# A change to a kernel

A Trainium2 kernel in Tile. Each change is traced through the code before it is run; then its result is given, and at the end why.

## The inputs

From the reference program:

~~~python
D_MODEL = 1024
BATCH = 1
SEQ = 256
DEPTH = 2
D_MIX = D_MODEL
GLA_HEADS = 4
GLA_DK = 64
GLA_DV = 128
GLA_QK = GLA_HEADS * GLA_DK
GLA_WIDTH = GLA_HEADS * GLA_DV
GLA_LOWRANK = 16
GLA_TAU = 16.0
GLA_CHUNK = 64
SSD_HEADS = 8
SSD_HEADDIM = 64
SSD_WIDTH = SSD_HEADS * SSD_HEADDIM
SSD_GROUPS = 2
SSD_STATE = 64
SSD_BC = SSD_GROUPS * SSD_STATE
SSD_CONV = 4
SSD_CONV_DIM = SSD_WIDTH + 2 * SSD_BC
SSD_CHUNK = 128
D_FF = 3584
N_EXPERTS = 8
TOP_K = 2
EPS = 1e-6
IN_SIZES = (GLA_QK, GLA_QK, GLA_WIDTH, GLA_WIDTH, GLA_LOWRANK,
            SSD_WIDTH, SSD_WIDTH, SSD_BC, SSD_BC, SSD_HEADS)
IN_SPLITS = [int(s) for s in np.cumsum(IN_SIZES)[:-1]]
D_IN_PROJ = int(sum(IN_SIZES))
kernel_name = "hybrid_gla_ssd_adaln_moe_trunk"
~~~

The reference program's inputs, by name, type and shape:

~~~text
x: float32 [1, 256, 1024]
c: float32 [1, 1024]
ada_w: float32 [2, 1024, 6144]
ada_b: float32 [2, 6144]
norm1_w: float32 [2, 1024]
w_in: float32 [2, 1024, 2840]
gla_a_w: float32 [2, 16, 256]
gla_a_b: float32 [2, 256]
gla_norm_w: float32 [2, 128]
conv_w: float32 [2, 4, 768]
conv_b: float32 [2, 768]
dt_bias: float32 [2, 8]
a_log: float32 [2, 8]
d_skip: float32 [2, 8]
ssd_norm_w: float32 [2, 512]
w_out: float32 [2, 1024, 1024]
norm2_w: float32 [2, 1024]
ffn_w_gate: float32 [1, 1024, 3584]
ffn_w_up: float32 [1, 1024, 3584]
ffn_w_down: float32 [1, 3584, 1024]
router_w: float32 [1, 1024, 8]
moe_w_gate: float32 [1, 8, 1024, 3584]
moe_w_up: float32 [1, 8, 1024, 3584]
moe_w_down: float32 [1, 8, 3584, 1024]
final_norm_w: float32 [1024]
~~~

## The kernel

This version passes the check below. Parts that the changes do not touch are left out, as marked.

~~~python
from collections import deque
from contextlib import ExitStack
import concourse.bass as bass
import concourse.tile as tile
from concourse import mybir
from concourse._compat import with_exitstack
F = mybir.dt.float32
R = mybir.dt.float32r
BF = mybir.dt.bfloat16
I32 = mybir.dt.int32
U32 = mybir.dt.uint32
AF = mybir.ActivationFunctionType
OP = mybir.AluOpType
AX = mybir.AxisListType
P = 128
D = 1024
DK = D // P
NL = 2
FF = 3584
FC = 512
NFC = FF // FC
# ... lines 22 to 28 stand in the diff
@with_exitstack
def trunk(ctx: ExitStack, tc: tile.TileContext, a: dict, out: bass.AP):
    nc = tc.nc
    pe, dve, act, pool, sp = nc.tensor, nc.vector, nc.scalar, nc.gpsimd, nc.sync
    const = ctx.enter_context(tc.tile_pool(name="const", bufs=1))
    wpool = ctx.enter_context(tc.tile_pool(name="wpool", bufs=NH))
    main = ctx.enter_context(tc.tile_pool(name="main", bufs=1))
    psum = ctx.enter_context(tc.tile_pool(name="psum", bufs=1, space=bass.MemoryType.PSUM))
    ctx.enter_context(tc.manual_schedule())
    uid = [0]
    def nm(s):
        uid[0] += 1
        return f"{s}_{uid[0]}"
    def ps_mm():
        return psum.tile([P, 512], F, name=nm("mm"), tag="mm", bufs=3)
    def ps_t():
        return psum.tile([P, 512], F, name=nm("pt"), tag="t", bufs=1)
    turn = [0]
    def ps_y(tag):
        return psum.tile([P, 512], F, name=nm("y"), tag=f"y{tag}", bufs=2)
    def ps_pair():
        turn[0] ^= 1
        return [ps_y(turn[0]), ps_y(turn[0])]
# ... lines 52 to 66 stand in the diff
            if kind == "bar":
                continue
            if kind == "ada":
                l, j, k = what
                view = a["ada_w"][l, k * 256:(k + 1) * 256, j * D:(j + 1) * D].rearrange("(k p) n -> p k n", p=P)
            elif kind == "adah":
                l, j, hf, k = what
                c0 = j * D + hf * 512
# ... lines 75 to 85 stand in the diff
            raws[i] = r
            n += 1
    def split_half(r, shape, i):
        n = shape[0] // 2
        src = r[:, i * n:(i + 1) * n]
        h = wpool.tile([P, n] + shape[1:], R, name=nm("wh"), tag="wh", bufs=NH)
        act.activation(h, src, AF.Copy)
        lo = wpool.tile([P, n] + shape[1:], R, name=nm("wl"), tag="wl", bufs=NH)
        dve.tensor_tensor(lo, src, h.bitcast(F), op=OP.subtract)
        return i * n, n, h, lo
    def fill(limit=99):
        while limit and state["out"] < NH and state["next"] < len(plan):
            i = state["next"]
            kind, what, shape = plan[i]
            if kind == "bar":
                return
            r = raws[i]
            if kind == "w":
                if state["part"] is None:
                    ready.append(split_half(r, shape, 0))
                    state["part"] = 1
                    state["out"] += 1
                    limit -= 1
                    continue
                ready.append(split_half(r, shape, 1))
                state["part"] = None
                state["out"] += 1
                limit -= 1
            elif kind == "ada":
# ... lines 115 to 117 left out
            state["next"] += 1
            del raws[i]
            pump()
    def pass_bar():
        assert plan[state["next"]][0] == "bar"
        state["next"] += 1
        pump()
# ... lines 125 to 127 left out
    def w_done(n=1):
        state["out"] -= n
        if later:
            later.popleft()()
        if not state["hold"]:
            fill()
    first = main.tile([P, 512], F, name="first", tag="rt", bufs=2)
    prow, brow, c_rows, jp = first[:102, 0:P], first[:96, P:256], first[:DK, 256:384], first[:, 384:512].bitcast(I32)
    sp.dma_start(c_rows, a["c"].rearrange("b (k p) -> (b k) p", p=P))
    x = main.tile([P, 2, D], F, name="x")
# ... lines 138 to 149 left out
    rw = const.tile([P, DK, NE], F, name="rw")
    sw = const.tile([P, NL, DK, 24], F, name="sw")
# ... lines 152 to 161 left out
    for i, name in enumerate(("dt_bias", "a_log", "d_skip")):
        pool.dma_start(dtb[:, i], dram(a[name], 0, [[0, P], [8, NL], [1, 8]]))
# ... lines 164 to 166 left out
    s_col = const.tile([P, DK], F, name="s_col")
    negA = const.tile([P, NL, 8], F, name="negA")
    pcol = const.tile([P, 102], F, name="pcol")
    bcol = const.tile([P, 2, 6, DK], F, name="bcol")
    mods = const.tile([P, NL, 6, DK], F, name="mods")
    msum = const.tile([P, NL, 6, DK], F, name="msum")
    pt = ps_t()
    pe.transpose(pt[:, :DK], c_rows, ident[:DK, :DK])
    act.activation(s_col, pt[:, :DK], AF.Silu)
    tri = const.tile([P, P], F, name="tri")
    dve.tensor_scalar(tri, jp, 0.0, None, op0=OP.is_ge)
    btri = const.tile([P, P], F, name="btri")
    dve.tensor_scalar(btri, jp, 0.0, 1.0 / 16.0, op0=OP.is_ge, op1=OP.mult)
    dve.memset(btri[0:64, 64:128], 0.0)
    bmask = btri.bitcast(I32)
    def pc(base, l, per, k):
        i = base + l * per + k
        return pcol[:, i:i + 1]
    def make_cols():
        p = ps_t()
        pe.transpose(p[:, :102], prow, ident[:102, :102])
        pe.transpose(p[:, 128:224], brow, ident[:96, :96])
# ... lines 189 to 194 stand in the diff
        else:
            dve.scalar_tensor_tensor(acc, w, s_col[:, k:k + 1], acc, op0=OP.mult, op1=OP.add)
    def ada_cols(l, j, hf):
        ks = slice(4 * hf, 4 * hf + 4)
        p = ps_t()
        for k in range(4):
            pe.transpose(p[:, k * P:(k + 1) * P], wide[l, j][:, hf, k * P:(k + 1) * P], ident)
        junk = main.tile([P, 512], F, name=nm("rt"), tag="rt", bufs=2)
        for k in range(4):
            act.activation(junk[:, k * P:(k + 1) * P], p[:, k * P:(k + 1) * P], AF.Copy,
                           accum_out=msum[:, l, j, 4 * hf + k:4 * hf + k + 1])
        dve.tensor_tensor(mods[:, l, j, ks], msum[:, l, j, ks], bcol[:, l, j, ks], op=OP.add)
    def ada_half_sum(l, j, hf, i, r):
        if j:
            if i == 0:
                wide[l, j, hf] = ps_y(0)
            acc = wide[l, j, hf][:1]
            for kk in range(4):
                k = 4 * i + kk
# ... lines 214 to 220 stand in the diff
        ks = slice(4 * hf, 4 * hf + 4)
        row = main.tile([P, 512], F, name=nm("rt"), tag="rt", bufs=2)
        act.activation(row[0:1], wide[l, 1, hf][:1], AF.Copy)
        p = ps_y(0)
        for k in range(4):
            pe.transpose(p[:, 256 + k:257 + k], row[0:1, k * P:(k + 1) * P], ident[:1, :1])
        dve.tensor_tensor(mods[:, l, 1, ks], p[:, 256:260], bcol[:, l, 1, ks], op=OP.add)
        p = ps_t()
        for k in range(4):
            pe.transpose(p[:, k * P:(k + 1) * P], wide[l, 0][:, hf, k * P:(k + 1) * P], ident)
        dve.tensor_reduce(msum[:, l, 0, ks], p.rearrange("p (k n) -> p k n", k=4), axis=AX.X, op=OP.add)
        dve.tensor_tensor(mods[:, l, 0, ks], msum[:, l, 0, ks], bcol[:, l, 0, ks], op=OP.add)
# ... lines 233 to 239 stand in the diff
        if i == 3:
            sums.append(6 * l + j)
            later.extend([lambda: None] * 4)
            later.append(lambda: ada_cols(l, j, 0))
            later.append(lambda: (ada_cols(l, j, 1), sums.popleft()))
    def ada_need(l, j):
        while sums and sums[0] <= 6 * l + j:
            later.popleft()()
    def mm3(ps, xh, xl, wh, wl, start, stop):
        pe.matmul(ps, xh, wh, start=start, stop=False)
        pe.matmul(ps, xl, wh, start=False, stop=False)
        pe.matmul(ps, xh, wl, start=False, stop=stop)
    def row_bcast(col):
        row = main.tile([P, D], F, name=nm("row"), tag="row", bufs=1)
        for hf in range(2):
# ... lines 255 to 261 left out
    def rstd(ss, n, width):
        r = main.tile([P, n], F, name=nm("rs"), tag="rs", bufs=4)
# ... lines 264 to 266 left out
    def row_stats(t):
        work = main.tile([P, 640], F, name=nm("xn"), tag="xn", bufs=2)
        ss = main.tile([P, 2], F, name=nm("ss"), tag="ss", bufs=2)
        def sq(hf):
            act.activation(work[:, P:], x[:, t, hf * 512:(hf + 1) * 512], AF.Square, accum_out=ss[:, hf:hf + 1])
        def finish():
            r = main.tile([P, 1], F, name=nm("rs"), tag="rs", bufs=4)
            dve.tensor_scalar(r, ss[:, 0:1], 1.0 / D, EPS, op0=OP.mult, op1=OP.add)
            dve.scalar_tensor_tensor(r, ss[:, 1:2], 1.0 / D, r, op0=OP.mult, op1=OP.add)
# ... lines 276 to 281 left out
    def residual(y, row, t, hf):
        hs = slice(hf * 512, (hf + 1) * 512)
        tmp = main.tile([P, 512], F, name=nm("rt"), tag="rt", bufs=2)
        dve.tensor_tensor(tmp, y[hf], row[:, hs], op=OP.mult)
        dve.tensor_tensor(x[:, t, hs], x[:, t, hs], tmp, op=OP.add)
    def scaled(eng, tmp, src, scale, shift):
        for k in range(len(scale)):
            if eng is act and shift is None:
                act.activation(tmp[:, k], src[:, k], AF.Copy, scale=scale[k])
            elif eng is act:
                act.activation(tmp[:, k], src[:, k], AF.Identity, scale=scale[k], bias=shift[k])
            elif shift is None:
# ... lines 294 to 296 left out
    def split_tmp(src, scale):
        return main.tile([P, len(scale), src.shape[-1]], F, name=nm("sct"), tag="rt", bufs=2)
# ... lines 299 to 302 left out
        dve.tensor_tensor(dst_l, tmp, dst_h.bitcast(F), op=OP.subtract)
# ... lines 304 to 312 left out
    def new_hT():
        h = main.tile([P, DK, 256], R, name=nm("hTh"), tag="hTh")
        lo = main.tile([P, DK, 256], R, name=nm("hTl"), tag="hTl")
        return h, lo
    def norm_cols(l, base, jsc, hf):
        am = main.tile([P, 4], F, name=nm("amh"), tag="amh", bufs=2)
# ... lines 319 to 337 left out
    def down_part(ys, t, xT, part, first, last, hfs=(0, 1)):
        k, wh, wl = part
        for hf in hfs:
            hs = slice(hf * 512, (hf + 1) * 512)
            mm3(ys[t][hf], xT[0][:, k, halves_of(t)], xT[1][:, k, halves_of(t)], wh[:, 0, hs], wl[:, 0, hs],
                first, last)
    def last_parts(k0s):
        parts = []
        for k0 in k0s:
            for _ in range(2):
                k, n, wh, wl = w_next()
                parts.append((k0 + k, wh, wl))
        return parts
    def handoff(ys, row, xT, k0s, norm, t0_work):
        l, base, jsc, jsh = norm
        parts = last_parts(k0s)
        state["hold"] = True
        sq0, fin0, diag0 = row_stats(0)
        sq1, fin1, diag1 = row_stats(1)
        for hf in range(2):
            for i, part in enumerate(parts):
                down_part(ys, 0, xT, part, False, i == 3, (hf,))
# ... lines 360 to 362 left out
        for i, part in enumerate(parts):
            down_part(ys, 1, xT, part, False, i == 3, (0,))
        residual(ys[1], row, 1, 0)
        sq1(0)
        for i, part in enumerate(parts):
            down_part(ys, 1, xT, part, False, i == 3, (1,))
# ... lines 369 to 373 left out
            if i == 0:
                while later:
# ... lines 376 to 387 left out
        state["hold"] = False
        pvs = []
        t0_work(hT, lambda: pvs.extend(norm_T(1, hf, dg1, q) for hf, q in enumerate(ps_pair())))
        norm_split(pvs, hT, 1, ams, sh)
        return hT
    am = const.tile([P, DK], F, name="am")
    rwa = const.tile([P, DK, NE], F, name="rwa")
    cst = const.tile([P, NE], F, name="cst")
    def router_consts():
        dve.scalar_tensor_tensor(am, mods[:, 1, 4], 1.0, pcol[:, 24:32], op0=OP.add, op1=OP.mult)
        dve.tensor_tensor(rwa, rw, am[:, :, None].to_broadcast([P, DK, NE]), op=OP.mult)
        p = ps_t()
        for k in range(DK):
            pe.matmul(p[:, :NE], mods[:, 1, 3, k:k + 1].to_broadcast([P, P]), rw[:, k], start=k == 0, stop=k == 7)
        dve.tensor_copy(cst, p[:, :NE])
    def wview(l, c0, c1, k0, k1):
        return a["w_in"][l, k0 * P:k1 * P, c0:c1].rearrange("(k p) n -> p k n", p=P)
    def tok_part(ps, hT, t, part, base=0):
        k0, n, wh, wl = part
# ... lines 407 to 411 left out
    def col_part(pss, hT, part, base=0, shared=False):
        k0, n, wh, wl = part
# ... lines 414 to 419 left out
    def first_t0(pss, held):
        def go(hT, mid):
            pss.extend([ps_mm(), ps_mm()])
            for i in range(4):
                if i == 3:
                    mid()
                part = w_next()
                held.append(part)
                tok_part(pss[0], hT, 0, part, 4 * (i // 2))
        return go
    def first_rest(pss, held, hT):
        for i, part in enumerate(held):
            tok_part(pss[1], hT, 1, part, 4 * (i // 2))
            w_done()
    def mixer(l, mp, hT, pz, held):
        swh = mp.tile([P, DK, 24], R, name=nm("swh"), tag="swh")
        swl = mp.tile([P, DK, 24], R, name=nm("swl"), tag="swl")
# ... lines 437 to 443 left out
        if l == 0:
            hT = new_hT()
            for i in range(2):
                pv = []
                for ps in (ps_mm, ps_t if i else ps_mm):
# ... lines 449 to 455 left out
                    pv.append(p)
                am = norm_cols(0, 0, 1, i)
                args = []
                for j in range(2):
                    k0 = 4 * i + 2 * j
                    args.append((hT[0][:, k0:k0 + 2], hT[1][:, k0:k0 + 2], pv[j],
# ... lines 462 to 464 left out
                if i == 0:
                    pz.extend([ps_mm(), ps_mm()])
                pass_bar()
                for _ in range(2):
                    part = w_next()
                    for t in range(2):
                        tok_part(pz[t], hT, t, part, 4 * i)
# ... lines 472 to 475 left out
                    small_split()
                    shared_part(px, 0)
        else:
            small_split()
            first_rest(pz, held, hT)
            px = ps_pair()
        psw = ps_t()
        for k in range(DK):
            mm3(psw[:24, :256], swh[:, k], swl[:, k], hT[0][:, k], hT[1][:, k], k == 0, k == 7)
        alrT = mp.tile([25, 256], F, name=nm("alrT"), tag="gm", bufs=1)
        pool.memset(alrT, 1.0)
        sz = mp.tile([P, 2, 512], F, name=nm("sz"), tag="sz")
# ... lines 488 to 496 stand in the diff
        att = []
        for t in range(2):
            z_t = mp.tile([P, 4, P], F, name=nm("attm"), tag=f"attm{t}")
            pool.memset(z_t, 0.0)
            att.append(z_t)
        ktt = mp.tile([P, 3, 256], F, name=nm("ktt"), tag="ktt")
        pool.memset(ktt, 0.0)
        s_pad = []
        for c in range(3):
            z_t = mp.tile([P, 4, P], F, name=nm("spad"), tag=f"spad{c}")
            pool.memset(z_t, 0.0)
            s_pad.append(z_t)
        s_ssd = mp.tile([P, 512], F, name=nm("sssd"), tag="sssd")
        pool.memset(s_ssd, 0.0)
        if l:
            shared_part(px, 0)
            shared_part(px, 0)
        shared_part(px, 4)
        p = ps_t()
        for t in range(2):
            pe.transpose(p[:, t * 32:t * 32 + 24], alrT[0:24, halves_of(t)], ident[:24, :24])
        dtt = mp.tile([P, 2, 8], F, name=nm("dtt"), tag="dtt")
        dve.tensor_tensor(dtt, p[:, :64].rearrange("p (t n) -> p t n", t=2)[:, :, 16:24],
                          dtb[:, 0, l][:, None, :].to_broadcast([P, 2, 8]), op=OP.add)
# ... lines 521 to 527 stand in the diff
                return pcol[:, cw + l * 24 + j * 6 + ct:cw + l * 24 + j * 6 + ct + 1]
            act.activation(xc[:, ct], xin[:, ct, 0:256], AF.Identity, scale=w_(0), bias=pc(cb, l, 6, ct))
            for j in range(1, 4):
                dve.scalar_tensor_tensor(xc[:, ct], xin[:, ct, j:j + 256], w_(j), xc[:, ct], op0=OP.mult, op1=OP.add)
        pbc = ps_pair()[0]
        for i in range(2):
            conv(2 * i)
            conv(2 * i + 1)
            shared_part([pbc], 0)
        act.activation(xin[:, 4:6, 3:259], pbc.rearrange("p (c t) -> p c t", c=2), AF.Copy)
        pq = ps_pair()
        shared_part(pq, 0)
        conv(4)
# ... lines 541 to 543 left out
        act.activation(xc[:, 0:4], xc[:, 0:4], AF.Silu)
        act.activation(xc[:, 4:6], xc[:, 4:6], AF.Silu)
        bTp = mp.tile([P, 2, 256], F, name=nm("bTp"), tag="a2", bufs=3)
        pool.memset(bTp, 0.0)
        for g in range(2):
            pool.tensor_copy(bTp[g * 64:(g + 1) * 64, g, :], xc[g * 64:(g + 1) * 64, 4, :])
        shared_part(pq, 4)
        pl = ps_t()
        for t in range(2):
            pe.matmul(pl[:, t * 256:(t + 1) * 256], alrT[:, halves_of(t)], gaw[:, l], start=True, stop=True)
        lfd = mp.tile([P, 528], F, name=nm("la"), tag="la")
        la = lfd[:, :512].rearrange("p (t d) -> p t d", t=2)
        lf, dta = lfd[:, :512], lfd[:, 512:528].rearrange("p (t h) -> p t h", t=2)
        if l == 0:
            act.activation(negA, dtb[:, 1], AF.Exp)
            dve.tensor_scalar(negA, negA, -1.0, None, op0=OP.mult)
        act.activation(dta, dtt, AF.Abs)
        act.activation(lf, pl, AF.Abs)
        act.activation(lfd, lfd, AF.Exp, scale=-1.0)
        act.activation(lfd, lfd, AF.Ln, bias=ones[:, 0:1])
# ... lines 564 to 574 stand in the diff
                pe.transpose(p[:, ct * P:(ct + 1) * P], xc[:, ct, halves_of(t)], ident)
            act.activation(xtok[:, t], p, AF.Copy)
            dve.tensor_tensor(xdt[:, t].rearrange(h8, h=8), p.rearrange(h8, h=8),
                              dtt[:, t, :, None].to_broadcast([P, 8, 64]), op=OP.mult)
        def v_part(ps, base):
            part = w_next()
            for t in range(2):
                tok_part(ps[t], hT, t, part, base)
            w_done()
        ees = []
        def decay(t, pcb):
# ... lines 586 to 596 stand in the diff
                    dve.tensor_tensor(dec[:, hs], pcb[i][:, :, 127], cum[:, 0, hs], op=OP.subtract)
                act.activation(dec, dec, AF.Exp)
        def masked(t):
            gm = mp.tile([P, 2, P], F, name=nm("gm"), tag="gm", bufs=1)
            dve.tensor_tensor(gm, pGv[:, t], tri[:, None, :].to_broadcast([P, 2, P]), op=OP.mult)
            eev = ees[t].rearrange("p (g h) i -> p g h i", g=2)
            for g in range(2):
                dve.tensor_tensor(eev[:, g], eev[:, g], gm[:, g, None, :].to_broadcast([P, 4, P]), op=OP.mult)
        pv = [ps_mm(), ps_mm()]
        dec = mp.tile([P, 8], F, name=nm("dec"), tag="dec")
        xp = ps_pair()
        v_part(pv, 0)
        x_tok(0, xp[0])
        v_part(pv, 0)
        pb = ps_mm()
        pbv = pb.rearrange("p (d t) -> p d t", d=2)
        for dt_ in range(2):
            for t in range(2):
                pe.matmul(pbv[:, dt_, halves_of(t)], la[:, t, halves_of(dt_)], btri, start=True, stop=True)
        pcum = ps_t()
        pe.matmul(pcum[:, :16], tri, dta.rearrange("p t h -> p (t h)"), start=True, stop=True)
        x_tok(1, xp[1])
        blast = mp.tile([P, 2, 4], F, name=nm("bl"), tag="bl")
# ... lines 620 to 626 stand in the diff
        qe = mp.tile([P, 2, 256], F, name=nm("qe"), tag="qe")
        dve.scalar_tensor_tensor(qe, qkT[:, 0:2], 0.125, eb, op0=OP.mult, op1=OP.mult)
        for b in range(2):
            ps_ = slice(b * 64, (b + 1) * 64)
            dve.tensor_tensor(kep[ps_, b::2, :], qkT[ps_, 2:4], enb[ps_], op=OP.mult)
        for c in range(1, 4):
            o = (c % 2) * 64
            pool.tensor_copy(qep[:, :, c - 1, o:o + 64], qe[:, :, c * 64:(c + 1) * 64])
        ap_ = ps_pair()
        ktl = mp.tile([P, 2, 256], F, name=nm("ktl"), tag="a2", bufs=3)
        for dt_ in range(2):
            for c in range(3):
# ... lines 639 to 642 left out
        dve.tensor_tensor(ktl[:, :, :192], ktl[:, :, :192], qkT[:, 2:4, :192], op=OP.mult)
        v_part(pv, 4)
        for t in range(2):
            p = ap_[t]
            for h in range(4):
                pe.matmul(p[:, h * P:(h + 1) * P], kep[:, h, halves_of(t)], qe[:, h // 2, halves_of(t)],
                          start=True, stop=True)
            dve.copy_predicated(att[t], bmask[:, None, :].to_broadcast([P, 4, P]),
                                p.rearrange("p (h i) -> p h i", h=4))
        decay(0, ps_pair())
        pG = ps_mm()
        pGv = pG.rearrange("p (t g i) -> p t g i", t=2, g=2)
        for t in range(2):
            for g in range(2):
                pe.matmul(pGv[:, t, g], bTp[:, g, halves_of(t)], xc[:, 5, halves_of(t)], start=True, stop=True)
        v_part(pv, 4)
        v = mp.tile([P, 2, 512], F, name=nm("v"), tag="v")
# ... lines 660 to 666 stand in the diff
                          v[:, c // 2, dt_ * 256:(dt_ + 1) * 256], start=True, stop=True)
            for dt_ in range(2):
                for b in range(2):
                    ps_ = slice(b * 64, (b + 1) * 64)
                    src = p[ps_, dt_ * 256 + b * P:dt_ * 256 + (b + 1) * P]
                    dst = s_pad[c][ps_, 2 * dt_ + b, :]
                    if c == 0:
                        dve.tensor_copy(dst, src)
                    else:
                        dve.scalar_tensor_tensor(dst, s_pad[c - 1][ps_, 2 * dt_ + b, :],
                                                 eb[ps_, dt_, c * 64 + 63:c * 64 + 64], src,
                                                 op0=OP.mult, op1=OP.add)
        def gla_out(t, po):
# ... lines 680 to 686 left out
            junk = main.tile([P, 4, P], F, name=nm("rt"), tag="rt", bufs=2)
# ... lines 688 to 690 left out
            dve.tensor_tensor(mg[:, t, 0:512].rearrange(h8, h=4), pov, r[:, :, None].to_broadcast([P, 4, P]),
                              op=OP.mult)
        yts = []
        def ssd_y(t, p):
            for h in range(8):
                pe.matmul(p[:, h * 64:(h + 1) * 64], ees[t][:, h], xdt[:, t, h * 64:(h + 1) * 64],
                          start=True, stop=True)
            yt = mp.tile([P, 512], F, name=nm("yt"), tag="a2", bufs=3)
            dve.tensor_tensor(yt.rearrange(h8, h=8), xtok[:, t].rearrange(h8, h=8),
                              dtb[:, 2, l, :, None].to_broadcast([P, 8, 64]), op=OP.mult)
            dve.tensor_tensor(yt, p, yt, op=OP.add)
            yts.append(yt)
        def ssd_norm(t):
# ... lines 704 to 706 left out
            act.activation(mg[:, t, 512:1024], yt, AF.Square, accum_out=ss)
            r = rstd(ss, 1, 512.0)
            dve.tensor_scalar(mg[:, t, 512:1024], yt, r, None, op0=OP.mult)
# ... lines 710 to 721 left out
        pe.transpose(p[:, :P], xc[:, 4, 0:P], ident)
# ... lines 723 to 725 left out
        dve.tensor_tensor(xdl.rearrange(h8, h=8), xdt[:, 0].rearrange(h8, h=8),
                          dec[:, :, None].to_broadcast([P, 8, 64]), op=OP.mult)
        y2 = ps_pair() + ps_pair()
        contrib(0, y2[0])
        v_part(pg, 0)
        pst = ps_t()
        pe.matmul(pst, btok, xdl, start=True, stop=True)
        for g in range(2):
            ps_ = slice(g * 64, (g + 1) * 64)
            act.activation(s_ssd[ps_, g * 256:(g + 1) * 256], pst[ps_, g * 256:(g + 1) * 256], AF.Copy)
        ssd_y(0, y2[1])
        masked(1)
        ssd_norm(0)
# ... lines 739 to 744 stand in the diff
        dve.tensor_tensor(yi.rearrange(h8, h=8), pyi.rearrange(h8, h=8),
                          ecum[:, 1, :, None].to_broadcast([P, 8, 64]), op=OP.mult)
        dve.tensor_tensor(yts[1], yts[1], yi, op=OP.add)
# ... lines 748 to 753 stand in the diff
            act.activation(sg[:, t], pg[t], AF.Silu)
        mT = new_hT()
        def merged_T(t, k0):
            ts_ = halves_of(t)
            cols = [pc(34, l, 4, k) if k0 else pc(32, l, 1, 0) for k in range(4)]
            split_cols(mT[0][:, k0:k0 + 4, ts_], mT[1][:, k0:k0 + 4, ts_], transpose4(mg[:, t], k0 // 4, ps_mm()), cols)
        merged_T(0, 4)
        if l:
            router_consts()
        gla_out(1, y2[0])
        merged_T(1, 4)
        for t in range(2):
            dve.tensor_tensor(mg[:, t, 0:512], mg[:, t, 0:512], sg[:, t], op=OP.mult)
        py = [ps_pair(), ps_pair()]
# ... lines 768 to 793 left out
    def tok_product(hT, nt):
        pss = [ps_mm() for _ in range(nt)]
        for i in range(4):
            part = w_next()
            for t in range(nt):
                tok_part(pss[t], hT, t, part, 4 * (i // 2))
# ... lines 800 to 816 left out
        pg, held = first
# ... lines 818 to 836 left out
    def expert(fp, hT, y, at=None):
        pend = None
        at = at or (lambda c, pos: None)
        for c in range(NFC):
            s = silu(fp, tok_product(hT, 1))
            at(c, "g")
            if pend is not None:
# ... lines 844 to 848 left out
            def mid():
                last.append(new_th(fp, P))
                transp(s[:, 0], last[0], 0)
            if pend is not None:
# ... lines 853 to 855 left out
        for hf in range(2):
            for _ in range(2):
# ... lines 858 to 862 left out
    def glu_items(wg, wu, wd, nt, each=None):
        def down(c):
            for i in range(2):
                f0 = c * FC + i * 256
                w_item(wd[f0:f0 + 256, :].rearrange("(k p) n -> p k n", p=P), [2, D])
# ... lines 868 to 870 left out
            for w in (wg, wu):
                for i in range(2):
                    w_item(w[i * 512:(i + 1) * 512, c * FC:(c + 1) * FC].rearrange("(k p) n -> p k n", p=P), [4, FC])
                    if each:
                        each()
            if c:
                down(c - 1)
        if nt == 2:
            down(NFC - 1)
        else:
            for hf in range(2):
                w_item(wd[(NFC - 1) * FC:, hf * 512:(hf + 1) * 512].rearrange("(k p) n -> p k n", p=P), [4, 512])
# ... lines 883 to 890 stand in the diff
        ix = mo.tile([P, 2, 8], U32, name="ix")
        ixf = mo.tile([P, 2, 8], F, name="ixf")
        oh = mo.tile([P, 2, 2, 8], F, name="oh")
        pr = mo.tile([P, 2, 2], F, name="pr")
        mr = mo.tile([P, 2, 8], F, name="mr")
        mb = mo.tile([P, 2, 8], BF, name="mb")
        gates = mo.tile([P, 2, 8], F, name="gates")
        pos = mo.tile([P, 2, 8], F, name="pos")
        cnt = mo.tile([P, 8], F, name="cnt")
        cmx = mo.tile([P, 1], F, name="cmx")
        cmi = mo.tile([P, 1], I32, name="cmi")
        shc = mods[:, l, 3]
        strib = mo.tile([P, P], BF, name="strib")
        pool.tensor_tensor(strib, tri, ident, op=OP.subtract)
        onesb = mo.tile([P, P], BF, name="onesb")
# ... lines 906 to 913 stand in the diff
            act.activation(xT[:, ks, halves_of(t)], pv, AF.Copy)
        def logits(t, p, hf):
            for kk in range(4 * hf, 4 * hf + 4):
                pe.matmul(p[:NE, :P], rwa[:, kk], xT[:, kk, halves_of(t)], start=kk == 0, stop=kk == 7)
        def choose(t, p, r):
            dve.tensor_copy(lgT[:, halves_of(t)], p[:NE, :P])
            pe.transpose(p[:, 256:264], lgT[:, halves_of(t)], ident[:NE, :NE])
            dve.scalar_tensor_tensor(lg[:, t], p[:, 256:264], r, cst, op0=OP.mult, op1=OP.add)
            dve.max(mx[:, t], lg[:, t])
            dve.max_index(ix[:, t], mx[:, t], lg[:, t])
            dve.tensor_copy(ixf[:, t], ix[:, t])
            dve.tensor_tensor(oh[:, t], iota_s[:, None, :8].to_broadcast([P, 2, 8]),
# ... lines 926 to 928 left out
        state["hold"] = True
        sq0, fin0, _ = row_stats(0)
        sq1, fin1, _ = row_stats(1)
        for hf in range(2):
            for i, part in enumerate(parts):
                down_part(ys, 0, mT, part, False, i == 3, (hf,))
# ... lines 935 to 937 left out
        for i, part in enumerate(parts):
            down_part(ys, 1, mT, part, False, i == 3, (0,))
# ... lines 940 to 942 left out
        for i, part in enumerate(parts):
            down_part(ys, 1, mT, part, False, i == 3, (1,))
# ... lines 945 to 947 left out
            if i == 1:
                stat_T(0, 0, ps_t())
                stat_T(0, 1, ps_mm())
        residual(ys[1], row, 1, 1)
        sq1(1)
        tp = ps_pair()
        stat_T(1, 0, tp[0])
        for hf in range(2):
            logits(0, pl[0], hf)
        stat_T(1, 1, tp[1])
        choose(0, pl[0], r0)
        r1 = fin1()
# ... lines 960 to 965 stand in the diff
        pe.matmul(pp[:, 8:16], onesb, mb[:, 0], start=False, stop=True)
        pe.matmul(pp[:, 16:24], onesb, mb[:, 0], start=True, stop=False)
        pe.matmul(pp[:, 16:24], onesb, mb[:, 1], start=False, stop=True)
        for t, r in enumerate((r0, r1)):
            dve.tensor_scalar(mr[:, t], mb[:, t], r, None, op0=OP.mult)
        dve.tensor_copy(pos, pp[:, 0:16].rearrange("p (t e) -> p t e", t=2))
        fill(1)
        def make_gates():
            dve.tensor_copy(cnt, pp[:, 16:24])
            dve.tensor_reduce(cmx, cnt, axis=AX.X, op=OP.max)
            dve.tensor_scalar(cmi, cmx, float(-P), 0.0, op0=OP.add, op1=OP.max)
            for t in range(2):
# ... lines 978 to 985 left out
        xgh = main.tile([P, 2, DK, P], R, name="xgh", tag="hTh")
        xgl = main.tile([P, 2, DK, P], R, name="xgl", tag="hTl")
        def slots(e, base):
            pm = mo.tile([P, 2, P], F, name=nm("pm"), tag="pm", bufs=2)
            if base:
                sl = mo.tile([P, 2], F, name=nm("sl"), tag="sl", bufs=2)
# ... lines 992 to 996 left out
        def gather(pm, hf, ps, eng=act):
            p = ps()
            hs = slice(hf * 512, (hf + 1) * 512)
            for t in range(2):
                pe.matmul(p, pm[:, t], x[:, t, hs], start=t == 0, stop=t == 1)
            xs = mo.tile([P, 512], F, name=nm("xs"), tag="xs", bufs=2)
            if eng is act:
# ... lines 1004 to 1012 left out
        def slots_T(pm, ps=ps_t):
            pT = mo.tile([P, 2, P], R, name=nm("pT"), tag="pT", bufs=2)
# ... lines 1015 to 1019 left out
        def y_split(y, hf, row=None):
            yh = mo.tile([P, 512], R, name=nm("yh"), tag="yh", bufs=2)
            yl = mo.tile([P, 512], R, name=nm("yl"), tag="yl", bufs=2)
            src = y[hf]
            if row is not None:
                src = main.tile([P, 512], F, name=nm("rt"), tag="rt", bufs=2)
# ... lines 1026 to 1029 left out
        def combine(e, pT, yhl, hf, first, dst, ps=ps_mm):
            hs = slice(hf * 512, (hf + 1) * 512)
            for t in range(2):
# ... lines 1033 to 1035 left out
                g = gates[:, t, e:e + 1]
                if first:
                    dve.tensor_scalar(dst[:, t, hs], p, g, None, op0=OP.mult)
                else:
                    dve.scalar_tensor_tensor(dst[:, t, hs], p, g, dst[:, t, hs], op0=OP.mult, op1=OP.add)
        def finisher():
            ss = mo.tile([P, 2, 2], F, name=nm("fss"), tag="fss")
            xf = mo.tile([P, 2, D], F, name=nm("xf"), tag="acc")
            def sq(hf):
                for t in range(2):
                    junk = main.tile([P, 512], F, name=nm("rt"), tag="rt", bufs=2)
                    act.activation(junk, xo[:, t, hf * 512:(hf + 1) * 512], AF.Square, accum_out=ss[:, t, hf:hf + 1])
# ... lines 1048 to 1054 stand in the diff
                    r = mo.tile([P, 1], F, name=nm("fr"), tag="fr", bufs=2)
                    dve.tensor_scalar(r, ss[:, t, 0:1], 1.0 / D, EPS, op0=OP.mult, op1=OP.add)
                    dve.scalar_tensor_tensor(r, ss[:, t, 1:2], 1.0 / D, r, op0=OP.mult, op1=OP.add)
                    pool.tensor_tensor(r, r, mhalf[:, 0:1], op=OP.pow)
                    rs.append(r)
                weigh(1)
                for t in range(2):
                    if t:
                        act.activation(xf[:, t], xf[:, t], AF.Copy, scale=rs[t])
                    else:
                        dve.tensor_scalar(xf[:, t], xf[:, t], rs[t], None, op0=OP.mult)
                    (act if t else sp).dma_start(out[0, t * P:(t + 1) * P, :], xf[:, t])
# ... lines 1067 to 1073 left out
        state["hold"] = False
# ... lines 1075 to 1077 left out
        for e in range(NE):
# ... lines 1079 to 1081 left out
            final = e == NE - 1
            def free():
                return ps_y(other)
            def at(c, where):
# ... lines 1086 to 1090 left out
                if prev is not None:
# ... lines 1092 to 1094 left out
                    if (c, where) == (0, "u"):
                        combine(pe_, ppT, y0, 0, pe_ == 0, acc, free)
                    if (c, where) == (1, "g"):
                        combine(pe_, ppT, nxt["y1"], 1, pe_ == 0, acc, free)
# ... lines 1099 to 1102 left out
                        nxt["pm"] = slots(e + 1, 0)
                    if (c, where) == (4, "u"):
                        nxt["xs"] = [gather(nxt["pm"], hf, free) for hf in range(2)]
                    if (c, where) == (5, "g"):
                        nxt["pT"] = slots_T(nxt["pm"], free)
                    if (c, where) == (5, "u"):
                        gather_T(e + 1, nxt["xs"][0], 0, free)
                    if (c, where) == (6, "g"):
                        gather_T(e + 1, nxt["xs"][1], 1, free)
                elif (c, where) in ((2, "g"), (3, "g")):
                    t = c - 2
                    for hf in range(2):
# ... lines 1115 to 1122 stand in the diff
        sq, weigh, write = finisher()
        y1 = y_split(y, 1, g2)
        combine(NE - 1, prev[1], prev[3], 0, False, xo)
        sq(0)
        combine(NE - 1, prev[1], y1, 1, False, xo)
        sq(1)
        weigh(0)
        write()
        wg, wu, wd = a["moe_w_gate"][0], a["moe_w_up"][0], a["moe_w_down"][0]
        over = nc.values_load(cmi[0:1, 0:1], min_val=0, max_val=P)
        with tc.If(over > 0):
            for e in range(NE):
# ... lines 1135 to 1139 left out
                first_item = len(plan)
                glu_items(wg[e], wu[e], wd[e], 1)
                assert state["next"] == first_item
                pump()
                fill()
                expert(mo, (xgh[:, e % 2], xgl[:, e % 2]), y)
                for hf in range(2):
                    combine(e, pT, y_split(y, hf, g2), hf, False, xo)
# ... lines 1148 to 1156 left out
    def mixer_items(l):
        def w(c0, c1, i):
            w_item(wview(l, c0, c1, 4 * i, 4 * i + 4), [4, 512])
        def more(n=1):
            for _ in range(n if l == 0 else 0):
                ada_next()
        z, xs_, q, v, g = (1552, 2064), (2064, 2576), (0, 512), (512, 1024), (1024, 1536)
        if l == 0:
            for i in range(2):
                for j in (1, 0):
                    plan.append(("adah", (0, j, 0, i), [4, 512]))
            plan.append(("bar", None, None))
            for i in range(2):
                plan.append(("adah", (0, 1, 1, i), [4, 512]))
            w(*z, 0)
            w(*xs_, 0)
            for i in range(2):
                plan.append(("adah", (0, 0, 1, i), [4, 512]))
            plan.append(("bar", None, None))
# ... lines 1176 to 1186 left out
                more(ns[i])
        for k0, n in ((4, 3), (6, 2), (0, 0), (2, 0)):
            w_item(a["w_out"][l, k0 * P:(k0 + 2) * P, :].rearrange("(k p) n -> p k n", p=P), [2, D])
            more(n)
        if l == 0:
            assert ada_rest[0] == (0, 5, 0), ada_rest[0]
    mixer_items(0)
    cnt_ = [0]
    def each():
        if cnt_[0] % 6 < 4:
            ada_next()
        cnt_[0] += 1
# ... lines 1199 to 1205 stand in the diff
    dgs = []
    for t in range(2):
        sq, fin, diag = row_stats(t)
        sq(0)
        sq(1)
        dgs.append(diag(fin()))
    fill()
    make_cols()
    with tc.tile_pool(name="mix0", bufs=1) as mp:
        py, g1, mT = mixer(0, mp, None, [], [])
    with tc.tile_pool(name="ffn", bufs=1) as fp:
        pss, held = [], []
        hT = handoff(py, g1, mT, (0, 2), (0, 16, 4, 3), first_t0(pss, held))
        ys = [ps_pair(), ps_pair()]
        g2 = [None]
        def at(c):
            if c == NFC - 1:
                g2[0] = row_bcast(mods[:, 0, 5])
# ... lines 1224 to 1229 stand in the diff
        py, g1, mT = mixer(1, mp, hT, pz, held)
    with tc.tile_pool(name="moe", bufs=1) as mo:
        moe(mo, py, g1, mT)
_INS = ["x", "c", "ada_w", "ada_b", "norm1_w", "w_in", "gla_a_w", "gla_a_b", "gla_norm_w", "conv_w", "conv_b",
        "dt_bias", "a_log", "d_skip", "ssd_norm_w", "w_out", "norm2_w", "ffn_w_gate", "ffn_w_up", "ffn_w_down",
        "router_w", "moe_w_gate", "moe_w_up", "moe_w_down", "final_norm_w"]
def kernel(**inputs):
    import numpy as np
    import concourse.bacc as bacc
    from concourse.bass_utils import run_bass_kernel_spmd
    nc = bacc.Bacc("TRN2", target_bir_lowering=False, num_devices=1)
    arrays, aps = {}, {}
    for name in _INS:
        v = np.ascontiguousarray(inputs[name])
        arrays["in_" + name] = v
        aps[name] = nc.dram_tensor("in_" + name, v.shape, mybir.dt.from_np(v.dtype), kind="ExternalInput").ap()
    o = nc.dram_tensor("out_0", (1, 256, D), F, kind="ExternalOutput").ap()
# ... lines 1247 to 1250 left out
~~~

## The check

Each version is built for the chip and then run in the instruction-level simulator with its race detector on. The run must end, and the outputs must be finite and agree with the reference within bounds. A version can fail by a data race, a semaphore race, a deadlock, NaN or inf, wrong values, a read of memory that it has not written, or a refusal by the build. The simulator fills memory that was never written with NaN and refuses most reads of bytes that still belong to an earlier tile. Tile gives a tile its slot at its first write; tiles of one tag take their slots in the order in which the code first writes them, while other ready work may be reordered; a deadlock over slots is found when the kernel is built.

## Change 1, to the kernel above

~~~diff
--- before.py
+++ after.py
@@ -22,7 +22,6 @@
 NE = 8
 EPS = 1e-6
 RAW = 6
-RAW_MOE = 2
 NH = 4
 def dram(ap, offset, dims):
     return bass.AP(tensor=ap.tensor, offset=ap.offset + offset, ap=dims)
@@ -52,15 +51,21 @@
     def halves_of(t):
         return slice(t * P, (t + 1) * P)
     plan = []
-    state = {"dma": 0, "next": 0, "part": None, "out": 0, "hold": False, "mo": None, "moe": 0}
+    state = {"dma": 0, "next": 0, "part": None, "out": 0, "hold": False}
+    extra, taken = [], {}
     raws, ready, later, sums = {}, deque(), deque(), deque()
     def w_item(view, shape):
         plan.append(("w", view, shape))
     def ada_item(l, j, i):
         plan.append(("ada", (l, j, i), [2, D]))
+    def big(tag, shape, dt=F):
+        return main.tile([P] + shape, dt, name=nm(tag), tag=tag)
+    def lend(*tags):
+        extra.extend(tags)
+        pump()
     def pump():
         n = sum(1 for i in raws if i >= state["next"])
-        while n < RAW + (RAW_MOE if state["mo"] else 0) and state["dma"] < len(plan):
+        while n < RAW + len(extra) and state["dma"] < len(plan):
             i = state["dma"]
             kind, what, shape = plan[i]
             state["dma"] += 1
@@ -75,11 +80,12 @@
                 view = a["ada_w"][l, k * 512:(k + 1) * 512, c0:c0 + 512].rearrange("(k p) n -> p k n", p=P)
             else:
                 view = what
-            n_moe = i - state["moe"]
-            if state["mo"] and n_moe >= RAW and n_moe % (RAW + RAW_MOE) >= RAW:
-                r = state["mo"].tile([P] + shape, F, name=nm("raw"), tag="raw", bufs=RAW_MOE)
+            if sum(1 for k in raws if taken.get(k) is None) < RAW:
+                taken[i] = None
+                r = wpool.tile([P] + shape, F, name=nm("raw"), tag="raw", bufs=RAW)
             else:
-                r = wpool.tile([P] + shape, F, name=nm("raw"), tag="raw", bufs=RAW)
+                taken[i] = next(g for g in extra if g not in [taken[k] for k in raws])
+                r = big(taken[i], shape)
             if i == 2:
                 small_loads()
             sp.dma_start(r, view)
@@ -189,6 +195,11 @@
         act.activation(pcol, p[:, :102], AF.Copy)
         act.activation(bcol.rearrange("p l j k -> p (l j k)"), p[:, 128:224], AF.Copy)
     wide = {}
+    accs = big("ada", [2, 2, 512])
+    n_acc = [0]
+    def ada_acc():
+        n_acc[0] ^= 1
+        return accs[:, n_acc[0]]
     def mult_add(acc, w, k):
         if k == 0:
             dve.tensor_scalar(acc, w, s_col[:, k:k + 1], None, op0=OP.mult)
@@ -214,7 +225,7 @@
                 pe.matmul(acc, s_col[:, k:k + 1], r[:, kk], start=k == 0, stop=k == 7)
         else:
             if (hf, i) == (0, 0):
-                wide[l, j] = main.tile([P, 2, 512], F, name=nm("acch"), tag="adaacc", bufs=2)
+                wide[l, j] = ada_acc()
             for kk in range(4):
                 mult_add(wide[l, j][:, hf], r[:, kk], 4 * i + kk)
     def ada_half_cols(l, hf):
@@ -233,7 +244,7 @@
     def ada_sum(l, j, i, r):
         if i == 0:
             ada_need(l, j - 2)
-            wide[l, j] = main.tile([P, 2, 512], F, name=nm("acc"), tag="adaacc", bufs=2)
+            wide[l, j] = ada_acc()
         acc = wide[l, j].rearrange("p h n -> p (h n)")
         for kk in range(2):
             mult_add(acc, r[:, kk], 2 * i + kk)
@@ -488,9 +499,10 @@
         for t in range(2):
             act.activation(sz[:, t], pz[t], AF.Silu)
         dve.tensor_copy(alrT[0:24, :], psw[:24, :256])
-        xin = mp.tile([P, 6, 259], F, name=nm("xin"), tag="xm", bufs=1)
+        xin = big("xm", [2048])[:, :6 * 259].rearrange("p (c t) -> p c t", c=6)
         pool.memset(xin[:, :, 0:3], 0.0)
-        kep = mp.tile([P, 4, 256], F, name=nm("kep"), tag="q4", bufs=2)
+        kq = big("q4", [2, 4, 256])
+        kep, qkT = kq[:, 0], kq[:, 1]
         pool.memset(kep, 0.0)
         qep = mp.tile([P, 2, 3, P], F, name=nm("qep"), tag="qep")
         pool.memset(qep, 0.0)
@@ -521,7 +533,8 @@
         shared_part(px, 4)
         for j in range(2):
             act.activation(xin[:, 2 * j:2 * j + 2, 3:259], px[j].rearrange("p (c t) -> p c t", c=2), AF.Copy)
-        xc = mp.tile([P, 6, 256], F, name=nm("xc"), tag="xc")
+        xce = big("xce", [8, 256])
+        xc, eb = xce[:, 0:6], xce[:, 6:8]
         cb, cw = 42, 54
         def conv(ct):
             def w_(j):
@@ -564,11 +577,10 @@
         dve.scalar_tensor_tensor(lf, pl, 0.0, lf, op0=OP.min, op1=OP.subtract)
         dve.scalar_tensor_tensor(dtt, dtt, 0.0, dta, op0=OP.max, op1=OP.add)
         dve.tensor_tensor(dta, dtt, negA[:, l][:, None, :].to_broadcast([P, 2, 8]), op=OP.mult)
-        qkT = mp.tile([P, 4, 256], F, name=nm("qkT"), tag="q4", bufs=2)
         for j in range(2):
             act.activation(qkT[:, 2 * j:2 * j + 2].rearrange("p c t -> p (c t)"), pq[j], AF.Copy)
-        xtok = mp.tile([P, 2, 512], F, name=nm("xtok"), tag="xtok")
-        xdt = mp.tile([P, 2, 512], F, name=nm("xdt"), tag="xdt")
+        xx = big("xx", [4, 512])
+        xtok, xdt = xx[:, 0:2], xx[:, 2:4]
         h8 = "p (h d) -> p h d"
         def x_tok(t, p):
             for ct in range(4):
@@ -586,11 +598,12 @@
             pcb = [q.rearrange("p (h i) -> p h i", h=4) for q in pcb]
             for h in range(8):
                 pe.matmul(pcb[h // 4][:, h % 4], dta[:, t, h:h + 1].to_broadcast([P, P]), tri, start=True, stop=True)
-            ee = mp.tile([P, 8, P], F, name=nm("ee"), tag="q4", bufs=2)
+            if t == 0:
+                ees.extend(big("q4", [2, 8, P])[:, i] for i in range(2))
+            ee = ees[t]
             for h in range(8):
                 act.activation(ee[:, h], pcb[h // 4][:, h % 4], AF.Relu, scale=-1.0, bias=cum[:, t, h:h + 1])
             act.activation(ee, ee, AF.Exp, scale=-1.0)
-            ees.append(ee)
             if t == 0:
                 for i in range(2):
                     hs = slice(4 * i, 4 * i + 4)
@@ -620,7 +633,6 @@
         dve.tensor_copy(blast, pbv[:, :, 63::64])
         cum = mp.tile([P, 2, 8], F, name=nm("cum"), tag="cum")
         dve.tensor_copy(cum, pcum[:, :16].rearrange("p (t h) -> p t h", t=2))
-        eb = mp.tile([P, 2, 256], F, name=nm("eb"), tag="eb")
         act.activation(eb, pbv, AF.Exp)
         enb = mp.tile([P, 2, 256], F, name=nm("enb"), tag="a2", bufs=3)
         act.activation(enb, pbv, AF.Exp, scale=-1.0)
@@ -660,7 +672,7 @@
         for t in range(2):
             act.activation(v[:, t], pv[t], AF.Copy)
         pg = [ps_mm(), ps_mm()]
-        mg = mp.tile([P, 2, D], F, name=nm("mg"), tag="xm", bufs=1)
+        mg = big("xm", [2, D])
         def contrib(c, p):
             for dt_ in range(2):
                 pe.matmul(p[:, dt_ * 256:(dt_ + 1) * 256], ktt[:, c, halves_of(dt_)],
@@ -739,6 +751,8 @@
         v_part(pg, 4)
         contrib(1, y2[0])
         ssd_y(1, y2[2])
+        if l:
+            lend("xx", "q4")
         pyi = ps_mm()
         pe.matmul(pyi, xc[:, 5, halves_of(1)], s_ssd, start=True, stop=True)
         yi = mp.tile([P, 512], F, name=nm("yi"), tag="a2", bufs=3)
@@ -748,6 +762,8 @@
         ssd_norm(1)
         v_part(pg, 4)
         contrib(2, y2[3])
+        if l:
+            lend("xce")
         gla_out(0, y2[1])
         sg = mp.tile([P, 2, 512], F, name=nm("sg"), tag="sg")
         for t in range(2):
@@ -883,8 +899,6 @@
     def moe(mo, ys, row, mT):
         l = 1
         acc = mo.tile([P, 2, D], F, name="acc", tag="acc")
-        fnw = mo.tile([P, D], F, name="fnw")
-        pool.dma_start(fnw, dram(a["final_norm_w"], 0, [[0, P], [1, D]]))
         lgT = mo.tile([NE, 256], F, name="lgT")
         lg = mo.tile([P, 2, 8], F, name="lg")
         mx = mo.tile([P, 2, 8], F, name="mx")
@@ -906,8 +920,7 @@
         pool.memset(onesb, 1.0)
         iota_s = mo.tile([P, P], F, name="iota_s")
         pool.iota(iota_s, pattern=[[1, P]], base=0, channel_multiplier=0, allow_small_or_imprecise_dtypes=True)
-        state["mo"] = mo
-        xT = mo.tile([P, DK, 256], F, name="xT", tag="xT")
+        xT = big("xm", [DK, 256])
         def stat_T(t, hf, p):
             pv = transpose4(x[:, t], hf, p)
             ks = slice(4 * hf, 4 * hf + 4)
@@ -960,6 +973,10 @@
         for hf in range(2):
             logits(1, pl[1], hf)
         choose(1, pl[1], r1)
+        lend("xm")
+        fnw = [main.tile([P, 512], F, name=nm("fnw"), tag="xn", bufs=2) for _ in range(2)]
+        for hf in range(2):
+            pool.dma_start(fnw[hf], dram(a["final_norm_w"], hf * 512, [[0, P], [1, 512]]))
         pp = ps_mm()
         pe.matmul(pp[:, 0:8], strib, mb[:, 0], start=True, stop=True)
         pe.matmul(pp[:, 8:16], strib, mb[:, 1], start=True, stop=False)
@@ -1048,7 +1065,7 @@
             def weigh(hf):
                 hs = slice(hf * 512, (hf + 1) * 512)
                 for t in range(2):
-                    dve.tensor_tensor(xf[:, t, hs], xo[:, t, hs], fnw[:, hs], op=OP.mult)
+                    dve.tensor_tensor(xf[:, t, hs], xo[:, t, hs], fnw[hf], op=OP.mult)
             def write():
                 rs = []
                 for t in range(2):
@@ -1115,8 +1132,10 @@
                         hs = slice(hf * 512, (hf + 1) * 512)
                         dve.tensor_tensor(acc[:, t, hs], acc[:, t, hs], g2[:, hs], op=OP.mult)
                         dve.tensor_tensor(xo[:, t, hs], x[:, t, hs], acc[:, t, hs], op=OP.add)
+            if e == NE - 2:
+                extra.remove("xm")
             if final:
-                xo = mo.tile([P, 2, D], F, name="xo", tag="xT")
+                xo = big("xm", [2, D])
             expert(mo, (xgh[:, e % 2], xgl[:, e % 2]), y, at=at)
             prev = (e, pT, y, nxt["y0"])
             pT = nxt.get("pT")
@@ -1199,7 +1218,6 @@
     glu_items(a["ffn_w_gate"][0], a["ffn_w_up"][0], a["ffn_w_down"][0], 2, each)
     assert not ada_rest, len(ada_rest)
     mixer_items(1)
-    state["moe"] = len(plan)
     for e in range(NE):
         glu_items(a["moe_w_gate"][0, e], a["moe_w_up"][0, e], a["moe_w_down"][0, e], 1)
     pump()
@@ -1224,6 +1242,7 @@
         ths = dense(fp, hT, ys, (pss, held), at)
         while later:
             later.popleft()()
+        lend("ada")
         pz, held = [], []
         hT = handoff(ys, g2[0], ths, (0, 2), (1, 0, 1, 0), first_t0(pz, held))
     with tc.tile_pool(name="mix1", bufs=1) as mp:
~~~

### Trace

1. Hunks in order.
- `RAW_MOE` goes; `state` loses "mo" and "moe"; `extra`, `taken`, `big`, `lend` arrive. `big` makes one `main` tile per call, under tag `tag`, in a pool with bufs=1.
- `pump`: limit `RAW + len(extra)`; a load goes to wpool "raw" (6 slots) or to a lent tag.
- `accs`, tag "ada", [2,2,512]; `ada_acc` toggles its half in both ada sums.
- `xin` and `mg` on "xm"; `kep`/`qkT` in one "q4" tile; `xc`/`eb` in "xce"; `xtok`/`xdt` in "xx".
- `decay`: `ees` filled at t == 0 from `big("q4", ...)`.
- `lend("xx", "q4")`, `lend("xce")` in layer 1, `lend("ada")` before the second handoff, `lend("xm")` in `moe`.
- `xT` and `xo` on "xm"; `fnw` becomes two [P,512] tiles on "xn"; `extra.remove("xm")` at e == 6.

2. `pump`: can `next(g for g in extra ...)` run dry? It is reached only with 6 wpool loads alive. The loop holds n < 6 + len(extra), so fewer than len(extra) lent tags are taken. First trip: extra is empty, n reaches 6, every load goes to wpool. After `lend("xm")`: five tags, 11 loads at most. After the remove, n < 10 with 6 in wpool leaves at most 3 taken loads against four names, so one is free even if "xm" is still held. `del raws[i]` precedes the next `pump()`, and the splits that read the raw are emitted before it. Sizes: [4,512] and [2,D] are both 2048 floats, 8 KiB, and each lent tile is 8 KiB (2·2·512, 2·4·256, 8·256, 4·512, 8·256). This holds.

3. "ada": could the toggle overwrite a half still to be read? j=0 takes half 1, j=2 half 0, j=3 half 1. The half-column reads of `wide[0, 0]` stand before or between the bars, ahead of j=3. After that `ada_need(l, j - 2)` drains the columns of j−2 before half reuse, and Tile tracks overlap within the tile. `lend("ada")` follows `while later: later.popleft()()`, and every ada item precedes the FFN's last down items, so no ada reader is traced afterwards.

4. "xm": xin, mg, xin, mg, xT, raw loads, xo. The last printed xin readers are the convolutions, ahead of mg. mg is last read by the `merged_T` transposes, before `moe`. xT's printed reader is `logits(1, ...)`, which comes before `lend("xm")`. Some helper lines afterwards are left out; the printed `gather` reads `x`. For xo, the name is withdrawn at e == 6, and an 11-item lookahead is consumed within that expert's 42 or so half-item trips, long before xo is written from (2,"g") of e == 7.

5. "xx" and "xce": xdt and xtok are read by `x_tok`, `xdl`, `ssd_y(0)` and `ssd_y(1)`; the lend follows `ssd_y(1, y2[2])`. eb is last read in `contrib(2, y2[3])`, xc in the `pyi` matmul; `lend("xce")` comes after both. eb is written by `act.activation(eb, pbv, AF.Exp)` before `qe` reads it. The order closes this.

6. `fnw`: are the two "xn" slots free? `row_stats(0)` and `row_stats(1)` took them; `fin0` and `fin1` run before `choose(1, ...)`. The loads are plain fp32 copies on the pool queue, and `weigh` reads `fnw[hf]` at [P,512], matching `hs`. Legal.

7. First "q4" tile: kep is last read by the `ap_` matmuls, qkT by the `ktl` product; both stand before `decay(0, ps_pair())`. So the first `ees` write follows them cleanly.

8. Now `ees.extend(big("q4", [2, 8, P])[:, i] for i in range(2))`. Does this make one tile? In a generator expression only `range(2)` is evaluated once; the element expression, with its `big(...)` call, runs on each trip. Trip i=0 makes tile A and keeps A[:, 0]; trip i=1 makes tile B and keeps B[:, 1]. These are two 8 KiB tiles on a tag with one slot. The removed code gave each `ee` one of two slots.

9. Lifetimes. A is first written by the Relu activations of `decay(0)`; its last reader is `ssd_y(0, y2[1])`, whose matmul takes `ees[t][:, h]`. B is first written by the Relu activations of `decay(1)`. The call to `decay(1)` is on a left-out line, but it must precede `masked(1)`, which multiplies `ees[1]` (in the old text `ees.append(ee)` made that element). `ssd_y(0, y2[1])` and `masked(1)` are adjacent printed lines, so `decay(1)` is traced before `ssd_y(0)`. B's first write therefore asks for the only slot while A still has a reader later in the code.

10. Is it only a delay? By pure data dependence, `ssd_y(0)` does not need B, so a scheduler free to reorder could put `ssd_y(0)` first. Against this stands `tc.manual_schedule()`, a hand order on each engine. The Trainium skill states that the ScalarE and VectorE queues are strict FIFO and that matmuls start and complete in program order. With the code's order, ACT stops at B's Relu.

11. Does something before `ssd_y(0)` then need ACT? `v_part(pg, 0)` ends in `w_done()`, hence `fill()` and `split_half`: `act.activation(h, src, AF.Copy)` sits behind the stopped Relu, and `dve.tensor_tensor(lo, src, h.bitcast(F), ...)` stops DVE. The g weights give four `v_part(pg, ...)` trips and three are printed, so one more stands in a left-out line. If it follows `decay(1)` and precedes `xdl` (a DVE product), `pst` waits on `xdl` and stands before `ssd_y(0)` on PE. That closes the circle: B waits for A's release, A for `ssd_y(0)`, PE for `xdl`, DVE for `lo`, ACT for B. In layer 0 an `ada_cols` popped between `decay(1)` and `pst` would give another route: its `ps_t()` tile (one slot) is read by ACT, and `pst = ps_t()` needs that slot. The exact link lies partly in left-out lines.

12. PSUM check of the same place: if `decay(1)` takes a `ps_pair()`, tags alternate, so `y2[1]` waits for `decay(0)`'s pair and not for `decay(1)`'s. That route does not add a cycle.

13. Space: main gains xm, q4, xx and xce, 32 KiB, largely taken from the mixer pool; `moe` loses two raws, fnw and xT, 28 KiB. The FFN pool's tiles are left out, so no total can be formed.

14. Weighing. All lends and name changes hold on the printed lines. The one fault is step 8: two tiles on a one-slot tag with overlapping lives in code order. It is met in layer 0, before any other change matters, and would be reported at build as a slot deadlock. The remaining chance of a pass is that ready work moves ahead of the stalled Relu.

Verdict before the run: it deadlocks (chance of passing: 32 in 100).

### Result

The version deadlocked.

~~~text
DeadlockException: Deadlock detected!
Tile q4_149_922 (needed by I-982, InstActivation from kernel.py::605) is waiting for a slot of tag 'q4' of pool 'main' (bufs=1); all of that tag's slots are held by q4_148_921.
Tile raw_175_1051 (needed by I-1052, InstDMACopy from kernel.py::91) is waiting for a slot of tag 'raw' of pool 'wpool' (bufs=6); all of that tag's slots are held by raw_131_836, raw_142_891, raw_143_895, raw_153_956, raw_161_1005, raw_162_1009.
If the tiles on a line above must be live at the same time, raise bufs= for their tag or give some of them another tag.
  line 1266, in kernel: with tile.TileContext(nc) as tc:
~~~

## Trying a fix

Step 8 names it: q4_148_921 and q4_149_922 are the generator's two `big("q4", ...)` tiles, with bufs=1, and I-982 is likely step 9's Relu. The wait of raw_175_1051 likely follows from it. A repair makes one tile and gives `ees` its two halves.

~~~diff
--- before.py
+++ after.py
@@ -600,5 +600,6 @@
                 pe.matmul(pcb[h // 4][:, h % 4], dta[:, t, h:h + 1].to_broadcast([P, P]), tri, start=True, stop=True)
             if t == 0:
-                ees.extend(big("q4", [2, 8, P])[:, i] for i in range(2))
+                eq = big("q4", [2, 8, P])
+                ees.extend([eq[:, 0], eq[:, 1]])
             ee = ees[t]
             for h in range(8):
~~~

One tile now holds both halves, so `decay(1)` writes the slot that `decay(0)` already has and waits for nothing. The tile follows the last uses of `kep` and `qkT`, and its own last reader, `ssd_y(1, y2[2])`, precedes `lend("xx", "q4")`. The printed list for `fnw` makes two tiles on purpose, with bufs=2. The remaining risk is what the deadlock hid: the lent tags in layer 1 and `moe`, and left-out readers. A pass is likely. Chance of passing: 80 in 100.

The patched version passed the check.

The pass confirms that one "q4" tile for both halves closes the slot deadlock, and the rest of the change passes with it; the patched version was not run on a chip. The patch cures the fault and gives up no part of the change. "waits for nothing" is too strong: the Relu of `decay(1)` still waits for its matmuls in PSUM. No other place to mend shows.

## Why change 1 failed

The rule comes from the code: each `big(...)` call makes a new `main` tile, and `big` passes no `bufs=`, so its tag has the one slot of `main`'s `bufs=1`. Two tiles of such a tag cannot be live together in code order when, under `tc.manual_schedule()`, the earlier one's last reader depends on work that stands behind the later one's first write. In the kernel before the change each `ee` had its own slot of "q4" with `bufs=2`.

On a chip. The build stops while the instructions are being ordered, so no program exists and nothing reaches a chip.

The trace in hindsight. Steps 8 and 9 decided it.

Step 4 is false in "42 or so half-item trips": an expert has 28 + 12 + 2 = 42 plan items, each split in two, so 84 halves. Step 5 is false in "read by `x_tok`": that function writes `xtok` and `xdt`. Step 3's "between the bars" rests on left-out lines: no call of `ada_half_cols` is printed.

Step 9 inferred the unprinted `decay(1)`, and the message's kernel.py::605 is the line of the Relu, by the hunk headers. Step 11 guessed the rest of the cycle from left-out lines. The message names only "q4" and "raw", so its route through `pst = ps_t()` is not shown. Step 12 holds only under its own "if", since what `decay(1)` takes is not printed.

The first result settles step 10's doubt: no reordering rescued the build. The patched version keeps the lends, tags and sizes, which closes step 13's open space total for the build.

To carry over. When several tiles are merged into one tile on a one-slot tag, check that the allocating call runs once, not inside a generator's element expression. If it runs more than once, check whether an earlier tile is still read after the next one's first write.
